# A change to a kernel

A Trainium2 kernel in raw Bass. Each change is traced through the code before it is run; then its result is given, and at the end why.

## The inputs

From the reference program:

~~~python
D_MODEL = 1024
BATCH = 1
SEQ = 512
DEPTH = 2
CHUNK = 64
MEM_LEN = 256
SGU_BLOCK = 128
A_GROUPS = 4
A_WIDTH = D_MODEL // 2
A_GROUP_DIM = A_WIDTH // A_GROUPS
POOL_WINDOWS = (2, 4, 8, 16)
B_WIDTH = D_MODEL // 2
B_GROUP_DIM = B_WIDTH // len(POOL_WINDOWS)
C_WIDTH = D_MODEL
CONV_K = 3
XATTN_HEADS = 4
XATTN_HEAD_DIM = D_MODEL // XATTN_HEADS
D_FF = ((8 * D_MODEL // 3 + 127) // 128) * 128
FFN_CONV_K = 3
LN_EPS = 1e-5
DEEPNORM_ALPHA = (2 * DEPTH) ** 0.25
DEEPNORM_BETA = (8 * DEPTH) ** -0.25
N_EVEN = (DEPTH + 1) // 2
N_ODD = DEPTH // 2
DEPTH_2 = 1
HEAD_DIM = 64
D_RWKV = 512
D_ATT = 512
D_MIX = D_RWKV + D_ATT
N_RWKV_HEADS = D_RWKV // HEAD_DIM
N_ATT_HEADS = D_ATT // HEAD_DIM
LORA_W = 64
LORA_A = 64
N_LEFT_CHUNKS = 8
BAND = (N_LEFT_CHUNKS + 1) * CHUNK
REL_CLIP = 128
N_REL = CHUNK + REL_CLIP
RMS_EPS = 1e-6
GN_EPS = 64e-5
D_SHIFT = 4 * D_RWKV + LORA_W + LORA_A
D_IN = D_SHIFT + 4 * D_ATT
_drawn_inputs = setup_inputs
def setup_inputs(seed=0):
    out = dict(first_inputs(seed))
    for name, value in second_inputs(seed + 1).items():
        if name != "x":
            out[name + "_2"] = value
    return out
def setup_inputs(seed=0):
    import zlib
    import numpy as np
    out = dict(_drawn_inputs(seed))
    spreads = {}
    factors = {'sgu_ln_g': 7.416,
     'sgu_ln_b': 8.0,
     'sgu_b': 2.964,
     'ffn_conv_b': 8.0,
     'b_ada_2': 4.616,
     'w2_2': 5.457,
     'k_k_2': 39.01,
     'k_a_2': 6.187,
     'lnx_g_2': 4.535,
     'lnx_b_2': 26.996,
     'q_norm_g_2': 8.0,
     'k_norm_g_2': 8.0,
     'rel_bias_2': 6.832}
    for name, (base, spread) in spreads.items():
        noise = np.random.default_rng([zlib.crc32(name.encode()), seed]).standard_normal(out[name].shape)
        drawn = base * np.exp(spread * noise) if base else spread * noise
        out[name] = jnp.asarray(drawn.astype(out[name].dtype))
    for name, factor in factors.items():
        out[name] = (out[name] * factor).astype(out[name].dtype)
    return out
~~~

## The kernel

This version passes the check below. Parts that the changes do not touch are left out, as marked.

~~~python
from contextlib import ExitStack
import concourse.bass as bass
from concourse import mybir
F = mybir.dt.float32
FR = mybir.dt.float32r
ALU = mybir.AluOpType
ACT = mybir.ActivationFunctionType
AX = mybir.AxisListType
P = 128
D = 1024
T = 512
DFF = 2816
ALPHA = 4.0 ** 0.25
NR = 4
NH = 5
# ... lines 16 to 29 left out
        self.sem, self.step, self.engine, self.latest = sem, step, engine, latest
        self.counted, self.values, self.n = counted, {}, 0
    def up(self, *names):
        self.n += self.step
        for name in names:
            self.values[name] = self.n
        self.latest[self.engine] = (self.sem, self.n)
        return self.sem, self.step
    def at(self, name):
        return self.sem, 1 if self.counted is None else self.counted[name]
class Banks:
# ... lines 41 to 43 left out
    def take(self, name):
        i = self.idle.pop(0)
        self.former[name], self.holder[i], self.place[name] = self.holder.get(i), name, i
        return self.tiles[i]
    def back(self, *names):
        self.idle += [self.place[name] for name in names]
    def tile(self, name):
        return self.tiles[self.place[name]]
    def vacant(self, name):
        old = self.former[name]
        if old is None or self.counted is None:
            return []
        return [self.counted[old]]
# ... lines 57 to 60 left out
def build(nc, I, out):
    with ExitStack() as ctx:
        def sb(name, shape, dt=F):
            return ctx.enter_context(nc.sbuf_tensor(name, shape, dt))
        XR = sb("XR", [P, 4, D])
        RAW = [sb(f"RAW{i}", [P, 2, 512]) for i in range(NR)]
        GB = sb("GB", [P, 2048])
# ... lines 68 to 76 left out
        with ExitStack() as operands:
            XH, XL = [operands.enter_context(nc.sbuf_tensor(name, [P, 8, T], FR)) for name in ("XH", "XL")]
            WH, WL = [[operands.enter_context(nc.sbuf_tensor(f"{name}{i}", [P, 2, 512], FR)) for i in range(NH)]
# ... lines 80 to 99 left out
            def sig(name, engine, step=1):
                if name not in sigs:
                    sigs[name] = Sig(semaphore(name), step, engine, latest, counted and counted[0][name])
                return sigs[name]
# ... lines 104 to 117 left out
def programs(nc, I, out, sig, ps, latest, XR, XH, XL, RAW, WH, WL, VH, VL, MH, ML, GB, BIG, BIGR, LATE, LATER, LAST, SCR, SCRR, CST,
# ... lines 119 to 138 left out
    chunks, first = [], {}
    def w_panels(stage, name, j, n=4):
        first[stage] = len(chunks)
# ... lines 142 to 153 left out
    def w_fast(l):
        first["ffn", l] = len(chunks)
        w = I["ffn_w_down"][l]
# ... lines 157 to 169 left out
    for l in range(2):
        if l == 0:
            for b, c0 in enumerate((512, 1024, 0)):
                w_panels(("ab", "vbu"[b]), "ab_w_in", c0 // 128)
# ... lines 174 to 208 left out
    for b in range(2):
        w_panels(("out2", b), "w_out_2", 4 * b)
    n_chunks = len(chunks)
    n_in2, n_out2 = first["in2", "k"], first["out2", 0]
    raw_of = [i % NR for i in range(n_in2)] + [i % 3 for i in range(n_chunks - n_in2)]
    half_of = [(i + 1) % NH for i in range(n_in2)] + [i % 3 for i in range(n_out2 - n_in2)] + [0, 1, 2, 0, 1, 3, 4, 2]
    def before(places, i):
        return max((j for j in range(i) if places[j] == places[i]), default=None)
    def raw(i):
        return RAW[raw_of[i]]
    def halves_of(i):
        return WH[half_of[i]], WL[half_of[i]]
    def columns(x, n=128):
        return x[:, :, :].rearrange("p a (b n) -> p (a b) n", n=n)
    w_in = [sig(f"w_in{i}", "dma", 16) for i in range(NR)]
    w_hi, w_lo = sig("w_hi", "A"), sig("w_lo", "V")
    gemm, turn = sig("gemm", "PE"), sig("turn", "PE")
# ... lines 226 to 233 stand in the diff
    ada_in = [sig(f"ada_in{i}", "dma", 16) for i in range(4)]
    kv_out = sig("kv_out", "A")
    start_v = sig("start_v", "V")
    ln_v, ln_g = sig("ln_v", "V"), sig("ln_g", "G")
    mix_pe, mix_a, mix_v, mix_g = sig("mix_pe", "PE"), sig("mix_a", "A"), sig("mix_v", "V"), sig("mix_g", "G")
# ... lines 239 to 242 left out
    sum_in = {name: [sig(f"sum_{name}{g}", "dma", 16) for g in range(2)] for name in ("t1", "t2", "t3", "t4")}
    tok_out, tok_in = sig("tok_out", "dma", 16), [sig(f"tok_in{i}", "dma", 16) for i in range(3)]
    dn_a = sig("dn_a", "A")
    made = {"hi": 0, "lo": 0, "w": 0}
    def hi_to(e, n):
        while made["hi"] < min(n, n_chunks):
            i = made["hi"]
            w = chunks[i][1]
            e.wait_ge(*w_in[raw_of[i]].at(i))
            if before(half_of, i) is not None:
                e.wait_ge(*gemm.at(("used", before(half_of, i))))
            if half_of[i] > 2 and i >= n_out2:
                e.wait_ge(*x_lo.at(("y2", 7)))
            e.activation(halves_of(i)[0][:, :, 0:w], raw(i)[:, :, 0:w], ACT.Copy).then_inc(*w_hi.up(i))
            made["hi"] += 1
    def lo_to(e, n):
        while made["lo"] < min(n, n_chunks):
            i = made["lo"]
            w = chunks[i][1]
            wh, wl = halves_of(i)
            e.wait_ge(*w_hi.at(i))
            e.tensor_tensor(wl[:, :, 0:w], raw(i)[:, :, 0:w], wh[:, :, 0:w].bitcast(F),
                            ALU.subtract).then_inc(*w_lo.up(i))
            made["lo"] += 1
    def load_to(e, n):
        while made["w"] < min(n, n_chunks):
            i = made["w"]
            if before(raw_of, i) is not None:
                e.wait_ge(*w_lo.at(before(raw_of, i)))
# ... lines 272 to 281 left out
            made["w"] += 1
    def mm3(e, o, lh, ll, rh, rl, start, stop):
        e.matmul(o, lh, rh, start=start, stop=False)
        e.matmul(o, lh, rl, start=False, stop=False)
        return e.matmul(o, ll, rh, start=False, stop=stop)
    def xa_x(kt, t):
        return XH[:, kt, 128 * t:128 * t + 128], XL[:, kt, 128 * t:128 * t + 128]
    def gemm_t(e, stage, nm, ntok=T, side=None, ready=None, order=(0, 1, 2, 3)):
        i0 = first[stage]
        bs = [ps.take((stage, m)) for m in range(nm)]
        for c in range(4):
            i = i0 + c
            wh, wl = halves_of(i)
            e.wait_ge(*w_lo.at(i))
            if ready and c == 0:
                for kt in range(2):
                    e.wait_ge(*ready(x_hi, kt))
                    for m in range(nm):
                        ms = slice(128 * m, 128 * m + 128)
                        if kt == 0:
                            for w in ps.vacant((stage, m)):
                                e.wait_ge(*w)
                        e.matmul(bs[m][:, 0:ntok], wh[:, kt, ms], XH[:, kt, 0:ntok], start=kt == 0, stop=False)
                        e.matmul(bs[m][:, 0:ntok], wl[:, kt, ms], XH[:, kt, 0:ntok], start=False, stop=False)
                    e.wait_ge(*ready(x_lo, kt))
# ... lines 307 to 309 left out
                r.then_inc(*gemm.up(("used", i)))
                continue
            for m in range(nm):
# ... lines 313 to 315 left out
                for k in range(2):
                    kt = 2 * c + k
                    if ready and m == 0:
                        e.wait_ge(*ready(x_lo, kt))
# ... lines 320 to 322 left out
                    if kt == 7:
                        r.then_inc(*gemm.up((stage, m), *[("used", i)] * (m == nm - 1)))
                    elif m == nm - 1 and k == 1:
                        r.then_inc(*gemm.up(("used", i)))
# ... lines 327 to 331 left out
    def gemm_c(e, stage, nm, side=None, per=2, each=iter(())):
        for m in range(nm):
            i = first[stage] + m
            wh, wl = [columns(w) for w in halves_of(i)]
            b = ps.take((stage, m))
            e.wait_ge(*w_lo.at(i))
            for w in ps.vacant((stage, m)):
                e.wait_ge(*w)
            for kt in range(8):
                r = mm3(e, b[:, :], wh[:, kt, :], wl[:, kt, :], XH[:, kt, :], XL[:, kt, :], kt == 0, kt == 7)
                if kt == 7:
                    r.then_inc(*gemm.up((stage, m), ("used", i)))
# ... lines 344 to 347 left out
    def keys_pe(e, l, *parts, ready=None):
        for n in parts:
            i = first["kvk", l, n]
            wh, wl = [columns(w) for w in halves_of(i)]
            b = ps.take(("kvk", l, n))
            e.wait_ge(*w_lo.at(i))
# ... lines 354 to 359 left out
            r.then_inc(*gemm.up(("kvk", l, n), ("used", i)))
            ps.back(("kvk", l, n))
    def values_pe(e, l, n):
        bs = [ps.take(("kvv", l, n, t)) for t in range(2)]
        for c in range(2):
            i = first["kvv", l, n] + c
            wh, wl = [columns(w, 256) for w in halves_of(i)]
            e.wait_ge(*w_lo.at(i))
            for t in range(2):
# ... lines 369 to 375 left out
                if c:
                    r.then_inc(*gemm.up(("kvv", l, n, t), *[("used", i)] * t))
                elif t:
                    r.then_inc(*gemm.up(("used", i)))
        ps.back(("kvv", l, n, 0), ("kvv", l, n, 1))
    def keys_act(e, l, *parts):
        for n in parts:
            hi_to(e, first["kvk", l, n] + 1)
            e.wait_ge(*gemm.at(("kvk", l, n)))
            e.activation(KT[:, n, :], ps.tile(("kvk", l, n))[:, 0:256], ACT.Copy).then_inc(
                *ps.empties(("kvk", l, n), kv_out, ("k", l, n)))
    def values_act(e, l, n):
        hi_to(e, first["kvv", l, n] + 2)
        for t in range(2):
            e.wait_ge(*gemm.at(("kvv", l, n, t)))
            e.activation(VT[:, t, 256 * n:256 * n + 256], ps.tile(("kvv", l, n, t))[:, 0:256], ACT.Copy).then_inc(
                *ps.empties(("kvv", l, n, t), kv_out, ("v", l, n, t)))
    def gemm_late(e, stage, nm, turned, order=(0, 1, 2, 3), fill=None):
        i0 = first[stage]
        bs = [ps.take((stage, m)) for m in range(nm)]
        for half in range(2):
            if half and fill:
                fill()
            e.wait_ge(*x_lo.at((turned, 2 * half + 1, 1)))
            cs = slice(256 * half, 256 * half + 256)
            for c in range(4):
                i = i0 + c
                wh, wl = halves_of(i)
                if half == 0:
                    e.wait_ge(*w_lo.at(i))
                for m in range(nm):
# ... lines 407 to 409 left out
                    for k in range(2):
# ... lines 411 to 414 left out
                        if half and kt == 7:
                            r.then_inc(*gemm.up((stage, m), *[("used", i)] * (m == nm - 1)))
                        elif half and m == nm - 1 and k == 1:
                            r.then_inc(*gemm.up(("used", i)))
# ... lines 419 to 423 left out
    def gemm_n(e, stage, xs, nc4, nt=4, final=None, ready=None, side=None):
        i0 = first[stage]
        bs = [ps.take((stage, t)) for t in range(nt)]
        cut = nc4 - 4 if final else nc4
        def part(c, t):
            i = i0 + c
            wh, wl = halves_of(i)
            if t == 0:
                e.wait_ge(*w_lo.at(i))
            if c == 0:
                for w in ps.vacant((stage, t)):
                    e.wait_ge(*w)
            for k in range(2):
                kt = 2 * c + k
                if ready and t == 0:
                    e.wait_ge(*ready(kt))
                xh, xl = xs(kt, t)
                r = mm3(e, bs[t][:, :], xh, xl, wh[:, k, :], wl[:, k, :], kt == 0, kt == 2 * nc4 - 1)
            if c == nc4 - 1:
                r.then_inc(*gemm.up((stage, t), *[("used", i)] * (t == nt - 1)))
            elif t == nt - 1:
                r.then_inc(*gemm.up(("used", i)))
        for c in range(cut):
            for t in range(nt):
                part(c, t)
                if side:
                    side()
                if c == nc4 - 1:
                    ps.back((stage, t))
        if final:
            for t in range(nt):
                for c in range(cut, nc4):
                    part(c, t)
                    if (t, c) in ((2, nc4 - 1), (3, cut + 1)):
                        final(t - 2)
                ps.back((stage, t))
    def turn_pe(e, n, t, src=None, halves=(0, 1)):
        x = XR[:, t, :] if src is None else src[:, t, :]
        for q in halves:
            b = ps.take((n, t, q))
            for w in ps.vacant((n, t, q)):
# ... lines 465 to 469 left out
    def turn_act(e, n, t, hi=XH, halves=(0, 1)):
        for q in halves:
            e.wait_ge(*turn.at((n, t, q)))
            e.activation(hi[:, 4 * q:4 * q + 4, 128 * t:128 * t + 128], k4(ps.tile((n, t, q))[:, :]),
                         ACT.Copy).then_inc(*x_hi.up((n, t, q)))
    def turn_dve(e, n, t, hi=XH, lo=XL, halves=(0, 1)):
        for q in halves:
            e.wait_ge(*x_hi.at((n, t, q)))
            e.tensor_tensor(lo[:, 4 * q:4 * q + 4, 128 * t:128 * t + 128], k4(ps.tile((n, t, q))[:, :]),
                            hi[:, 4 * q:4 * q + 4, 128 * t:128 * t + 128].bitcast(F),
                            ALU.subtract).then_inc(*ps.empties((n, t, q), x_lo, (n, t, q)))
    xt, memt, zero = big(0, 4096, 8), big(7264, 2048, 8), big(9312, 256)
    KT, VT = late(0, 2048, 8), late(2048, 2048, 2)
    rp = big(11500, 384)[0:8, :]
    wmT = big(9824, 512, 4)
    lg, lb = SCR[:, 0:512], SCR[:, 512:1024]
    sgb, pw = big(10336, 512, 4), big(10848, 512, 4)
    vt = big(2048, 2048, 4)
# ... lines 488 to 494 stand in the diff
        e.wait_ge(*x_in[i].at("x"))
        e.activation(XH[:, x_part(i), :], xt[:, x_part(i), :], ACT.Copy).then_inc(*x_hi.up(("x", i)))
    def x_lo_dve(e, i):
        e.wait_ge(*x_hi.at(("x", i)))
        e.tensor_tensor(XL[:, x_part(i), :], xt[:, x_part(i), :], XH[:, x_part(i), :].bitcast(F),
# ... lines 500 to 518 stand in the diff
                if k == 0:
                    for w in ps.vacant((n, t)):
                        e.wait_ge(*w)
                e.matmul(bs[t][:, :], xh[t], wh, start=k == 0, stop=False)
            e.wait_ge(*x_lo.at(("x", k)))
            for t in range(4):
                e.matmul(bs[t][:, :], xl[t], wh, start=False, stop=False)
# ... lines 526 to 535 stand in the diff
                    xh, xl = xa_x(2 * c + k, t)
                    r = mm3(e, bs[t][:, :], xh, xl, wh[:, k, :], wl[:, k, :], False, (c, k) == (3, 1))
                if c == 3:
                    r.then_inc(*gemm.up((n, t), *[("used", i0 + c)] * (t == 3)))
                elif t == 3:
                    r.then_inc(*gemm.up(("used", i0 + c)))
        ps.back(*[(n, t) for t in range(4)])
    def start_pe(e):
        e.wait_ge(*start_v.at("zero"))
        for _ in range(5):
            e.matmul(ps.tiles[7][:, 0:256], zero[:, 0:128], zero, start=True, stop=True)
        v_pe(e)
# ... lines 548 to 559 stand in the diff
            e.wait_ge(*mem_in[q].at("mem"))
            e.activation(MH[:, mem_part(q), :], memt[:, mem_part(q), :], ACT.Copy).then_inc(*x_hi.up(("mem", q)))
        hi_to(e, 3 + NH)
        for t in range(4):
            e.wait_ge(*gemm.at((("ab", "v"), t)))
            e.activation(vt[:, t, :], ps.tile((("ab", "v"), t))[:, :], ACT.Gelu_apprx_tanh).then_inc(
# ... lines 566 to 569 left out
        e.wait_ge(*vec_in.at("vec"))
        e.activation(ca, cc, ACT.Tanh, scale=0.5).then_inc(*c_a.up("tanh"))
        e.dma_start(rp[:, 127:319], I["rel_rev"]).then_inc(*rel_in.up("rel"))
        e.wait_ge(*start_v.at("rel"))
        e.dma_start(d_rel, rp).then_inc(*rel_out.up("rel"))
# ... lines 575 to 586 stand in the diff
            e.wait_ge(*x_hi.at(("mem", q)))
            e.tensor_tensor(ML[:, mem_part(q), :], memt[:, mem_part(q), :], MH[:, mem_part(q), :].bitcast(F),
                            ALU.subtract).then_inc(*x_lo.up(("mem", q)))
        lo_to(e, 3 + NH)
        for t in range(4):
# ... lines 592 to 606 left out
    def load_gb(e, name, g, b):
        e.dma_start(GB[:, 0:D], g.partition_broadcast(P)).then_inc(*gb_in.up())
        e.dma_start(GB[:, 1024:1024 + D], b.partition_broadcast(P)).then_inc(*gb_in.up(name))
    def start_pool(e):
        e.wait_ge(*mem_in[1].at("mem"))
        e.dma_start(lg, I["sgu_ln_g"][0].partition_broadcast(P)).then_inc(*mixw_in.up())
        e.dma_start(lb, I["sgu_ln_b"][0].partition_broadcast(P)).then_inc(*mixw_in.up())
        e.dma_start(wmT, I["sgu_w_t"]).then_inc(*mixw_in.up())
        e.dma_start(sgb, I["sgu_b"][0].partition_broadcast(P)).then_inc(*mixw_in.up())
# ... lines 616 to 628 stand in the diff
            e.dma_start(memt[:, mem_part(q), :], I["mem_t"].rearrange("p (k n) -> p k n", n=256)[:, mem_part(q), :]).then_inc(
                *mem_in[q].up("mem"))
        load_to(e, NR + 4)
        e.dma_start(CST[:, :], I["cst"]).then_inc(*cst_in.up("cst"))
        load_to(e, first["ab", "u"] + 4)
        for t in range(4):
            e.dma_start(XR[:, t, :], I["x"][0][128 * t:128 * t + 128, :]).then_inc(*xr_in.up("x"))
# ... lines 636 to 638 left out
    def norm_g_dve(e, x, n, t, nstat, g, loaded):
# ... lines 640 to 643 left out
        e.scalar_tensor_tensor(out=x, in0=x, scalar=mv[:, t, 0:1], in1=g, op0=ALU.subtract,
# ... lines 645 to 662 left out
    def out_ln_pe(e, n, ready):
# ... lines 664 to 667 left out
        gemm_n(e, (*n, 0), xa_x, 4, ready=ready)
        gemm_n(e, (*n, 1), xa_x, 4, final=behind)
# ... lines 670 to 684 left out
    def rows_ln_dve(e, n, i):
        g, b = GB[:, 0:1024], GB[:, 1024:2048]
# ... lines 687 to 727 left out
    def ab_act(e):
        hi_to(e, first["ab", "b"] + 4 + NH)
        e.wait_ge(*mix_g.at("edges"))
        for m in range(4):
            e.wait_ge(*gemm.at((("ab", "b"), m)))
            e.activation(xb[:, m, 16:528], ps.tile((("ab", "b"), m))[:, :], ACT.Copy).then_inc(
# ... lines 734 to 741 left out
        for m in range(4):
            e.wait_ge(*mix_v.at(("ya", m)))
            e.activation(XH[:, m, :], uT[:, m, :], ACT.Copy).then_inc(*x_hi.up(("ab", m)))
        for g in range(4):
            e.wait_ge(*mix_v.at(("yb", g)))
            e.activation(XH[:, 4 + g, :], pooled[:, g, :], ACT.Copy).then_inc(*x_hi.up(("ab", 4 + g)))
    def ab_dve(e):
# ... lines 749 to 755 left out
        for g in range(4):
# ... lines 757 to 768 left out
            e.scalar_tensor_tensor(out=pooled[:, g, :], in0=src[:, 16:528], scalar=1.0 / w, in1=xb[:, g, 16:528],
                                   op0=ALU.mult, op1=ALU.subtract).then_inc(*mix_v.up())
            e.tensor_tensor(edge[:, 0:w], src[:, 16:16 + w], invc[:, 0:w], ALU.mult).then_inc(*mix_v.up())
            e.wait_ge(*latest["V"])
            e.tensor_tensor(pooled[:, g, 0:w], edge[:, 0:w], xb[:, g, 16:16 + w],
                            ALU.subtract).then_inc(*mix_v.up(("pooled", g)))
        for m in range(5):
# ... lines 776 to 778 left out
            if m:
                e.wait_ge(*x_hi.at(("ab", m - 1)))
                e.tensor_tensor(XL[:, m - 1, :], uT[:, m - 1, :], XH[:, m - 1, :].bitcast(F),
                                ALU.subtract).then_inc(*x_lo.up(("ab", m - 1)))
        for g in range(5):
# ... lines 784 to 787 left out
            if g:
                e.wait_ge(*x_hi.at(("ab", 3 + g)))
                e.tensor_tensor(XL[:, 3 + g, :], pooled[:, g - 1, :], XH[:, 3 + g, :].bitcast(F),
                                ALU.subtract).then_inc(*x_lo.up(("ab", 3 + g)))
# ... lines 792 to 808 left out
    def c_act(e, turned):
# ... lines 810 to 815 left out
        for b in range(6):
            hi_to(e, first["c", b] + 4 + NH)
            if b in (0, 2):
                for m in range(4):
                    e.wait_ge(*gemm.at((("c", b), m)))
                    e.activation(ch[:, 2 * b + m, 2:514], ps.tile((("c", b), m))[:, :], ACT.Copy).then_inc(
                        *ps.empties((("c", b), m), mix_a, ("c", 2 * b + m)))
        e.wait_ge(*gemm.at((("c", 5), 3)))
        for j in range(8):
            e.wait_ge(*mix_v.at(("y", j)))
            e.activation(XH[:, j, :], cv[:, j, :], ACT.Copy).then_inc(*x_hi.up(("c", j)))
        values_act(e, 1, 1)
        keys_act(e, 1, 7)
    def c_dve(e, turned):
# ... lines 830 to 858 left out
        for j in range(8):
            e.wait_ge(*x_hi.at(("c", j)))
            e.tensor_tensor(XL[:, j, :], cv[:, j, :], XH[:, j, :].bitcast(F), ALU.subtract).then_inc(*x_lo.up(("c", j)))
# ... lines 862 to 928 left out
    def cross_act(e, l, turned):
# ... lines 930 to 939 left out
        e.wait_ge(*x_lo.at(("ab" if l == 0 else "c", 7)))
        def keys(h):
# ... lines 942 to 946 left out
            e.activation(Kh[h], KT[:, 2 * h:2 * h + 2, :], ACT.Copy).then_inc(*xa_a.up(("kh", l, h)))
        def memory(h):
            c = slice(256 * h, 256 * h + 256)
            e.wait_ge(*kv_out.at(("v", l, h, 1)))
            e.activation(Vh[:, :, c], VT[:, :, c], ACT.Copy).then_inc(*xa_a.up(("vh", l, h, 0), ("vh", l, h, 1)))
        def memory_new(n):
            hi_to(e, first["kvv", l, n] + 2)
            for t in range(2):
                e.wait_ge(*gemm.at(("kvv", l, n, t)))
                e.activation(Vh[:, t, 256 * n:256 * n + 256], ps.tile(("kvv", l, n, t))[:, 0:256], ACT.Copy).then_inc(
# ... lines 957 to 960 left out
        for b in range(2):
            hi_to(e, first["q", l, b] + 4 + NH)
            for m in range(4):
                e.wait_ge(*gemm.at((("q", l, b), m)))
                e.activation(Qh[4 * b + m], ps.tile((("q", l, b), m))[:, :], ACT.Copy).then_inc(*xa_a.up(("qh", l, 4 * b + m)))
# ... lines 966 to 983 left out
        def turns(h):
            for mt in range(2):
# ... lines 986 to 988 left out
                e.activation(PTh[h % 2][:, mt, :], ps.tile(("pt", l, h, mt))[:, :], ACT.Copy).then_inc(
                    *xa_a.up(("pt", l, h, mt)))
        def values(h):
            for d in range(2):
                e.wait_ge(*xa_pe.at(("pv", l, h, d)))
                e.activation(XH[:, 2 * h + d, :], ps.tile(("pv", l, h, d))[:, :], ACT.Copy).then_inc(
# ... lines 995 to 1007 left out
    def cross_dve(e, l, turned):
# ... lines 1009 to 1013 left out
        def keys(h):
            e.wait_ge(*xa_a.at(("kh", l, h)))
            e.tensor_tensor(Kl[h], KT[:, 2 * h:2 * h + 2, :], Kh[h].bitcast(F), ALU.subtract).then_inc(*xa_v.up(("kl", l, h)))
        def memory(h):
            c = slice(256 * h, 256 * h + 256)
            e.wait_ge(*xa_a.at(("vh", l, h, 1)))
            e.tensor_tensor(Vl[:, :, c], VT[:, :, c], Vh[:, :, c].bitcast(F), ALU.subtract).then_inc(
                *xa_v.up(("vl", l, h, 0), ("vl", l, h, 1)))
        def memory_new(n):
            c = slice(256 * n, 256 * n + 256)
            for t in range(2):
                e.wait_ge(*xa_a.at(("vh", l, n, t)))
                e.tensor_tensor(Vl[:, t, c], ps.tile(("kvv", l, n, t))[:, 0:256], Vh[:, t, c].bitcast(F),
                                ALU.subtract).then_inc(*ps.empties(("kvv", l, n, t), xa_v, ("vl", l, n, t)))
# ... lines 1028 to 1184 left out
        j, key = 2 * nb + i, (("up", l, nb), 2 + i)
# ... lines 1186 to 1242 left out
        e.tensor_tensor(hT[:, j, :], gc[i], ps.tile((("up", l, nb), i))[:, :], ALU.mult).then_inc(
            *ps.empties((("up", l, nb), i), ffn_v, ("h", l, j)))
# ... lines 1245 to 1343 left out
    def item_lo(e, l, n):
        e.wait_ge(*x_hi.at(("item", l, n)))
        hi, lo = item_home(l, n)
        e.tensor_tensor(item_view(n, lo), item_from(n), item_view(n, hi).bitcast(F), ALU.subtract).then_inc(
            *x_lo.up(("item", l, n)))
    def sums_pool(e, l, step):
        w = I["ffn_w_down"][l]
        place = {"t2": 0, "t3": 1, "t1": 2, "t4": 3}
        def part(name, g):
# ... lines 1353 to 1389 left out
    def down_pe(e, l):
        n, i0 = ("ffn", l), first["ffn", l]
# ... lines 1392 to 1394 left out
        def operand(m, at):
            hi, lo = item_home(l, m)
# ... lines 1397 to 1399 left out
        def product(key, m, at, i, k, start, stop):
            wh, wl = halves_of(i)
            xh, xl = operand(m, at)
            return mm3(e, ps.tile(key)[:, :], xh, xl, wh[:, k, :], wl[:, k, :], start, stop)
# ... lines 1404 to 1420 left out
        def part(name, q, u):
# ... lines 1422 to 1458 left out
    def down_act(e, l):
        n, i0 = ("ffn", l), first["ffn", l]
# ... lines 1461 to 1489 left out
    def down_dve(e, l):
        n, i0 = ("ffn", l), first["ffn", l]
# ... lines 1492 to 1623 left out
    B = [big(2048 * i, 2048) for i in range(6)]
    L = [late(2048 * i, 2048) for i in range(4)]
# ... lines 1626 to 1633 left out
    back_x, back_y = sig("back_x", "dma", 16), sig("back_y", "dma", 16)
# ... lines 1635 to 1858 left out
    def att_dve_run(e):
        def scores(n):
            i = n % 8
            for k in (n, n + 1):
                h, q = att_of(k)
                nk = 128 * (q + 1)
                lo, s, b = max(0, nk - 256), Sb[k % 8], ps.tile(("as", k))
# ... lines 1866 to 1913 left out
        j, key = MU[name] + m, (("in2", name), m)
# ... lines 1915 to 1921 left out
        o, key = HOME[name][m][:, 1:512], (("in2", name), m)
# ... lines 1923 to 1992 left out
        key = (("in2", name), t)
# ... lines 1994 to 2255 left out
                e.tensor_tensor(B[2], B[5], B[2], ALU.mult).then_inc(*pr_v.up("kt"))
# ... lines 2257 to 2276 left out
    both = SCR[:, 0:1024].rearrange("p (s n) -> p s n", s=2)
# ... lines 2278 to 2285 left out
    def b3(key, at=0, n=4):
# ... lines 2287 to 2301 left out
    def inverse_pe(e, t):
# ... lines 2303 to 2309 left out
        def masked(name, src):
            bs = [bank(name, par) for par in range(2)]
# ... lines 2312 to 2320 left out
        for n in range(turns):
# ... lines 2322 to 2324 left out
            if n == 1:
                bs = [bank("l", par) for par in range(2)]
# ... lines 2327 to 2336 left out
            if 2 <= n < 12 and n % 2 == 0:
                bs = [bank("ix", lv, g) for g in range(2)]
# ... lines 2339 to 2348 left out
            if 2 <= n < 12 and n % 2:
                bs = [bank("t", lv, g) for g in range(2)]
# ... lines 2351 to 2388 left out
    def inverse_act(e, t):
        turns, ka_at, nv_at = turns_of(t)
        for n in range(turns):
            lv = n // 2
            if 2 <= n < 12 and n % 2:
                for g in range(2):
# ... lines 2395 to 2400 left out
                    e.activation(o, b, ACT.Copy).then_inc(*ps.empties(("t", lv, g, t), iv_a, ("t", lv, g, t)))
            if n == nv_at:
                for name, dst in (("nv", NV[t]), ("y0", Y0[t]), ("bk", Bk[t % 2]), ("kk", Kk[t % 2])):
# ... lines 2404 to 2408 left out
                    e.activation(dst, ps.tile((name, t))[:, :], ACT.Copy).then_inc(*ps.empties((name, t), iv_a, (name, t)))
# ... lines 2410 to 2459 left out
    def state_pe(e, t):
# ... lines 2461 to 2466 left out
        for c in (2 * t, 2 * t + 1):
            pp, other = pps[c % 2], pps[1 - c % 2]
            bs = [bank(("w", par), c) for par in range(2)]
# ... lines 2470 to 2503 left out
    def state_act(e, t):
        for c in (2 * t, 2 * t + 1):
# ... lines 2506 to 2510 left out
            e.activation(Us[c % 2][pp, 0:256], ps.tile(("u", c))[pp, 0:256], ACT.Copy).then_inc(*st_a.up())
            e.activation(Us[c % 2][pp, 256:512], ps.tile(("u", c))[other, 256:512], ACT.Copy).then_inc(
# ... lines 2513 to 2599 left out
    gate = L[0][:, 1024:2048]
    xs = [B[1][:, 0:1024], B[1][:, 1024:2048], B[2][:, 0:1024], B[2][:, 1024:2048]]
    rows_out = out[0].rearrange("(a p) n -> p a n", p=P)
    o_pe, o_a, o_v = sig("o_pe", "PE"), sig("o_a", "A"), sig("o_v", "V")
    stored = sig("stored", "dma", 16)
# ... lines 2605 to 2610 left out
    def back_x_sync(e):
        e.wait_ge(*st_pe.at(("y", 7)))
        e.wait_ge(*spx.at("x"))
        e.dma_start(B[1], d_x[:, 0:2048]).then_inc(*back_x.up())
        e.dma_start(B[2], d_x[:, 2048:4096]).then_inc(*back_x.up("x"))
    def closing_pe(e):
        for n in range(8):
            if n in (2, 3):
                j = n - 2
                b = ps.take(("gate", j))
                for w in ps.vacant(("gate", j)):
                    e.wait_ge(*w)
                e.wait_ge(*o_v.at(("dg", 7)))
                for k in range(4):
                    r = e.matmul(b[:, 128 * k:128 * k + 128], ones, dg[:, 4 * j + k, :], start=True, stop=True)
                r.then_inc(*o_pe.up(("gate", j)))
                ps.back(("gate", j))
            yield
    def closing_act(e):
        for n in range(8):
            if n in (2, 3):
                j = n - 2
                e.wait_ge(*o_pe.at(("gate", j)))
                e.activation(gate[:, 512 * j:512 * j + 512], ps.tile(("gate", j))[:, :], ACT.Copy).then_inc(
                    *ps.empties(("gate", j), o_a, ("gate", j)))
            yield
    def closing_dve(e):
        e.wait_ge(*st_pe.at(("y", 7)))
        e.memset(ones, 1.0).then_inc(*o_v.up())
        for n in range(12):
            if n < 2:
                for k in range(4 * n, 4 * n + 4):
                    e.tensor_scalar(dg[:, k, :], ident, mod[:, 16 + k:17 + k], None, ALU.mult).then_inc(*o_v.up(("dg", k)))
            t = (n - 4) // 2
            ts, yT = slice(128 * t, 128 * t + 128), v4(NV[t])
# ... lines 2646 to 2655 left out
    def gated(t):
# ... lines 2657 to 2659 left out
    def out_x(kt, t):
        if t == 0 and kt < 4:
            return y0[0][:, kt, :], y0[1][:, kt, :]
        return xa_x(kt, t)
    def split_act(e, t):
# ... lines 2665 to 2667 left out
        e.activation(gated(t)[0], v4(NV[t]), ACT.Copy).then_inc(*x_hi.up(("yr", t)))
    def split_dve(e, t):
        e.wait_ge(*x_hi.at(("yr", t)))
        e.tensor_tensor(gated(t)[1], v4(NV[t]), gated(t)[0].bitcast(F), ALU.subtract).then_inc(*x_lo.up(("yr", t)))
    def half_act(e, m):
        e.wait_ge(*at_v.at(("y", m)))
        e.activation(XH[:, 4 + m, :], sga[m], ACT.Copy).then_inc(*x_hi.up(("y2", 4 + m)))
    def half_dve(e, m):
        e.wait_ge(*x_hi.at(("y2", 4 + m)))
        e.tensor_tensor(XL[:, 4 + m, :], sga[m], XH[:, 4 + m, :].bitcast(F), ALU.subtract).then_inc(*x_lo.up(("y2", 4 + m)))
    def out_dma(e, t, j):
        cs = slice(512 * j, 512 * j + 512)
        e.wait_ge(*o_v.at((t, j)))
        e.dma_start(rows_out[:, t, cs], xs[t][:, cs]).then_inc(*stored.up((t, j)))
    def out_row_dve(e, t, j):
        key, cs = (("out2", j), t), slice(512 * j, 512 * j + 512)
        x = GB[:, 512 * t:512 * t + 512]
        e.wait_ge(*gemm.at(key))
        e.wait_ge(*o_a.at(("gate", 1)))
        if j:
            e.wait_ge(*o_v.at((t, 0)))
        e.tensor_tensor(x, ps.tile(key)[:, :], gate[:, cs], ALU.mult).then_inc(*ps.empties(key, o_v, (t, j, "gated")))
# ... lines 2690 to 2695 stand in the diff
            for run in list(runs):
                if next(run, "end") == "end":
                    runs.remove(run)
            if not runs:
                return
# ... lines 2701 to 2713 left out
    def second_pe(e):
# ... lines 2715 to 2718 left out
            if n < 8:
                out_part_pe(e, n // 2, n % 2)
            elif n < 10:
                out_part_pe(e, n - 8, 2)
        for t in (2, 3):
# ... lines 2724 to 2730 stand in the diff
        for n in range(11):
            next(late, None)
            if n < 3:
                split_act(e, n + 1)
            if n in (3, 4, 5):
                half_act(e, n - 3)
            if n == 2:
                hi_to(e, n_out2 + 3)
            if n == 7:
                hi_to(e, n_out2 + 4)
# ... lines 2741 to 2749 stand in the diff
        for n in range(11):
            next(late, None)
            if n < 3:
                split_dve(e, n + 1)
            if n == 3:
# ... lines 2755 to 2757 left out
            if n == 8:
                lo_to(e, n_out2 + 4)
        half_dve(e, 3)
        lo_to(e, n_chunks - 1)
        for t in range(3):
# ... lines 2763 to 2770 stand in the diff
        dense_pool(e, rwkv(e, prep_own, tail_own, inverse_turns, state_turns, normed_pool), {"ak": behind(2, norm_qk_pool(e, 0)), "g": norm_qk_pool(e, 1)}, iter(()), iter(()))
    def out_part_pe(e, t, c):
        b = ps.tile((("out2", 0), t)) if c else ps.take((("out2", 0), t))
        i = n_out2 + c
        wh, wl = halves_of(i)
        if c == 0:
            for w in ps.vacant((("out2", 0), t)):
                e.wait_ge(*w)
            e.wait_ge(*x_lo.at(("yr", t)))
        if c >= 2:
            e.wait_ge(*x_lo.at(("y2", 2 * c + 1)))
        if t == 0:
            e.wait_ge(*w_lo.at(i))
        for k in range(2):
            kt = 2 * c + k
            xh, xl = out_x(kt, t)
            r = mm3(e, b[:, :], xh, xl, wh[:, k, :], wl[:, k, :], kt == 0, kt == 7)
        if c == 3:
            r.then_inc(*gemm.up((("out2", 0), t), *[("used", i)] * (t == 3)))
# ... lines 2790 to 2795 stand in the diff
        out_ln_pe(e, ("mix", 0), lambda kt: x_lo.at(("ab", kt)))
        for l in range(2):
            if l:
                c_pe(e, ("ffn", 0))
                out_ln_pe(e, ("mix", 1), lambda kt: x_lo.at(("c", kt)))
            cross_pe(e, l, ("mix", l))
            out_ln_pe(e, ("xa", l), lambda kt, l=l: x_lo.at(("xa", l, kt)))
# ... lines 2803 to 2834 left out
    def gpsimd(e):
# ... lines 2836 to 2838 left out
        for l in range(2):
            for name, after, g, b in (("mix", "xa", "ln_xa_g", "ln_xa_b"), ("xa", "ffn", "ln_ffn_g", "ln_ffn_b"),
# ... lines 2841 to 2865 left out
                if k < 2:
                    e.wait_ge(*ln_v.at(((name, l), 3)))
                    load_gb(e, (after, k), I[g][k], I[b][k])
# ... lines 2869 to 2916 left out
    up = inputs["ffn_w_up"].reshape(2, 4, 2, P, 2, 11, 256).transpose(0, 5, 1, 3, 2, 4, 6)
# ... lines 2918 to 2960 left out
def kernel(**inputs):
# ... lines 2962 to 2966 left out
    arrays, I = {}, {}
# ... lines 2968 to 2978 left out
    for name, a in arrays.items():
        I[name] = nc.dram_tensor(name, a.shape, _mybir.dt.from_np(a.dtype), kind="ExternalInput").ap()
# ... lines 2981 to 2984 left out
~~~

## The check

Each version is built for the chip and then run in the instruction-level simulator with its race detector on. The run must end, and the outputs must be finite and agree with the reference within bounds. A version can fail by a data race, a semaphore race, a deadlock, NaN or inf, wrong values, a read of memory that it has not written, or a refusal by the build. The simulator fills memory that was never written with NaN and refuses most reads of bytes that still belong to an earlier tile.

## Change 1, to the kernel above

~~~diff
--- before.py
+++ after.py
@@ -226,8 +226,8 @@
     x_hi, x_lo = sig("x_hi", "A"), sig("x_lo", "V")
     cst_in, vec_in = sig("cst_in", "dma", 16), sig("vec_in", "dma", 16)
     mem_in = [sig(f"mem_in{q}", "dma", 16) for q in range(2)]
-    x_in = [sig(f"x_in{i}", "dma", 16) for i in range(5)]
-    v0_in = [sig(f"v0_in{k}", "dma", 16) for k in range(2)]
+    x_in = [sig(f"x_in{i}", "dma", 16) for i in range(6)]
+    v0_in = [sig(f"v0_in{k}", "dma", 16) for k in range(4)]
     xr_in = sig("xr_in", "dma", 16)
     gb_in, mixw_in = sig("gb_in", "dma", 16), sig("mixw_in", "dma", 16)
     rel_in, rel_out, early_in = [sig(n, "dma", 16) for n in ("rel_in", "rel_out", "early_in")]
@@ -488,7 +488,7 @@
     ca = SM[:, 188:196]
     cc = VEC[:, vcol["c"]:vcol["c"] + 8]
     def x_part(i):
-        return slice(i, i + 1) if i < 2 else slice(2 * i - 2, 2 * i)
+        return slice(i, i + 1) if i < 4 else slice(2 * i - 4, 2 * i - 2)
     def mem_part(q):
         return slice(4 * q, 4 * q + 4)
     def x_hi_act(e, i):
@@ -500,19 +500,21 @@
                         ALU.subtract).then_inc(*x_lo.up(("x", i)))
     def v0_hi_act(e, k):
         e.wait_ge(*v0_in[k].at("w"))
-        e.activation(WH[half_of[0]][:, k, :], RAW[0][:, k, :], ACT.Copy).then_inc(*w_hi.up(("v0", k), *[0] * k))
-        made["hi"] = k
+        c, j = k // 2, k % 2
+        e.activation(WH[half_of[c]][:, j, :], RAW[c][:, j, :], ACT.Copy).then_inc(*w_hi.up(("v0", k), *[c] * j))
+        made["hi"] = c + j
     def v0_lo_dve(e, k):
         e.wait_ge(*w_hi.at(("v0", k)))
-        e.tensor_tensor(WL[half_of[0]][:, k, :], RAW[0][:, k, :], WH[half_of[0]][:, k, :].bitcast(F),
-                        ALU.subtract).then_inc(*w_lo.up(("v0", k), *[0] * k))
-        made["lo"] = k
+        c, j = k // 2, k % 2
+        e.tensor_tensor(WL[half_of[c]][:, j, :], RAW[c][:, j, :], WH[half_of[c]][:, j, :].bitcast(F),
+                        ALU.subtract).then_inc(*w_lo.up(("v0", k), *[c] * j))
+        made["lo"] = c + j
     def v_pe(e):
         n, i0 = ("ab", "v"), first["ab", "v"]
         bs = [ps.take((n, t)) for t in range(4)]
-        for k in range(2):
+        for k in range(4):
             xh, xl = [[x[:, k, 128 * t:128 * t + 128] for t in range(4)] for x in (XH, XL)]
-            wh, wl = [w[:, k, :] for w in halves_of(i0)]
+            wh, wl = [w[:, k % 2, :] for w in halves_of(i0 + k // 2)]
             e.wait_ge(*x_hi.at(("x", k)))
             e.wait_ge(*w_hi.at(("v0", k)))
             for t in range(4):
@@ -526,10 +528,11 @@
             e.wait_ge(*w_lo.at(("v0", k)))
             for t in range(4):
                 r = e.matmul(bs[t][:, :], xh[t], wl, start=False, stop=False)
-        r.then_inc(*gemm.up(("used", i0)))
-        for c in range(1, 4):
+            if k % 2:
+                r.then_inc(*gemm.up(("used", i0 + k // 2)))
+        for c in range(2, 4):
             wh, wl = halves_of(i0 + c)
-            e.wait_ge(*x_lo.at(("x", c + 1)))
+            e.wait_ge(*x_lo.at(("x", c + 2)))
             e.wait_ge(*w_lo.at(i0 + c))
             for t in range(4):
                 for k in range(2):
@@ -548,12 +551,11 @@
         keys_pe(e, 0, 0, ready=lambda kt: x_lo.at(("mem", kt // 4)))
         keys_pe(e, 0, 1, 2, 3, 4, 5, 6)
     def start_act(e):
-        for k in range(2):
+        for k in range(4):
             x_hi_act(e, k)
             v0_hi_act(e, k)
-        made["hi"] = 1
-        for c in range(1, 4):
-            x_hi_act(e, c + 1)
+        for c in range(2, 4):
+            x_hi_act(e, c + 2)
             hi_to(e, c + 1)
         hi_to(e, NH)
         for q in range(2):
@@ -575,12 +577,11 @@
     def start_dve(e):
         e.memset(zero, 0.0).then_inc(*start_v.up("zero"))
         e.memset(nhalf, -0.5).then_inc(*start_v.up("nhalf"))
-        for k in range(2):
+        for k in range(4):
             x_lo_dve(e, k)
             v0_lo_dve(e, k)
-        made["lo"] = 1
-        for c in range(1, 4):
-            x_lo_dve(e, c + 1)
+        for c in range(2, 4):
+            x_lo_dve(e, c + 2)
             lo_to(e, c + 1)
         lo_to(e, NH)
         for q in range(2):
@@ -616,13 +617,14 @@
         e.dma_start(pw, I["pool_w"][0].rearrange("g c d -> c g d")).then_inc(*mixw_in.up("mixw"))
         e.dma_start(VEC[:, :], I["vec"]).then_inc(*vec_in.up("vec"))
     def start_sync(e):
-        xs_in, w = I["x_t"].rearrange("p (k n) -> p k n", n=T), I["ab_w_in"][4]
-        for k in range(2):
+        xs_in = I["x_t"].rearrange("p (k n) -> p k n", n=T)
+        for k in range(4):
+            c, j = k // 2, k % 2
             e.dma_start(xt[:, x_part(k), :], xs_in[:, x_part(k), :]).then_inc(*x_in[k].up("x"))
-            e.dma_start(RAW[0][:, k, :], w[:, 512 * k:512 * k + 512]).then_inc(*v0_in[k].up("w"))
-        made["w"] = 1
-        for c in range(1, 4):
-            e.dma_start(xt[:, x_part(c + 1), :], xs_in[:, x_part(c + 1), :]).then_inc(*x_in[c + 1].up("x"))
+            e.dma_start(RAW[c][:, j, :], I["ab_w_in"][4 + c][:, 512 * j:512 * j + 512]).then_inc(*v0_in[k].up("w"))
+        made["w"] = 2
+        for c in range(2, 4):
+            e.dma_start(xt[:, x_part(c + 2), :], xs_in[:, x_part(c + 2), :]).then_inc(*x_in[c + 2].up("x"))
             load_to(e, c + 1)
         for q in range(2):
             load_to(e, NR + q)
@@ -2690,6 +2692,17 @@
         e.wait_ge(*back_x.at("x"))
         e.wait_ge(*o_v.at((t, j, "gated")))
         e.tensor_tensor(xs[t][:, cs], xs[t][:, cs], x, ALU.add).then_inc(*o_v.up((t, j)))
+    def out_end_dve(e, q):
+        key = (("out2", 1), 3, q)
+        cs = slice(512 + 256 * q, 768 + 256 * q)
+        x = GB[:, 1536 + 256 * q:1792 + 256 * q]
+        e.wait_ge(*gemm.at(key))
+        e.wait_ge(*o_a.at(("gate", 1)))
+        e.wait_ge(*o_v.at((3, 0)))
+        e.tensor_tensor(x, ps.tile(key)[:, 0:256], gate[:, cs], ALU.mult).then_inc(*o_v.up((3, 1, q, "gated")))
+        e.wait_ge(*back_x.at("x"))
+        e.wait_ge(*o_v.at((3, 1, q, "gated")))
+        e.tensor_tensor(xs[3][:, cs], xs[3][:, cs], x, ALU.add).then_inc(*o_v.up((3, 1, q)))
     def in_turns(*runs):
         runs = list(runs)
         while True:
@@ -2724,7 +2737,7 @@
             out_part_pe(e, t, 2)
         for t in range(4):
             out_part_pe(e, t, 3)
-        gemm_n(e, ("out2", 1), out_x, 4, final=lambda t: None)
+        out_end_pe(e)
     def second_act(e):
         late = behind(4, att_act_run(e))
         dense_act(e, rwkv(e, prep_act, tail_act, inverse_act, state_act, normed_act), {"ak": behind(2, norm_qk_act(e, 0)), "g": norm_qk_act(e, 1)}, late, closing_act(e))
@@ -2741,9 +2754,13 @@
         half_act(e, 3)
         hi_to(e, n_chunks)
         for j in range(2):
-            for t in range(4):
+            for t in range(4 - j):
                 out_dma(e, t, j)
-        e.wait_ge(*stored.at((3, 1)))
+        for q in range(2):
+            cs = slice(512 + 256 * q, 768 + 256 * q)
+            e.wait_ge(*o_v.at((3, 1, q)))
+            e.dma_start(rows_out[:, 3, cs], xs[3][:, cs]).then_inc(*stored.up((3, 1, q)))
+        e.wait_ge(*stored.at((3, 1, 1)))
     def second_dve(e):
         late = behind(4, att_dve_run(e))
         dense_dve(e, rwkv(e, prep_dve, tail_dve, inverse_dve, state_dve, normed_dve), {"ak": behind(2, norm_qk_dve(e, 0)), "g": norm_qk_dve(e, 1)}, late, closing_dve(e))
@@ -2763,8 +2780,10 @@
             out_row_dve(e, t, 0)
         lo_to(e, n_chunks)
         out_row_dve(e, 3, 0)
-        for t in range(4):
+        for t in range(3):
             out_row_dve(e, t, 1)
+        for q in range(2):
+            out_end_dve(e, q)
     def second_pool(e):
         prep_pool(e)
         mask_pool(e)
@@ -2790,6 +2809,23 @@
             ps.back((("out2", 0), t))
         elif t == 3:
             r.then_inc(*gemm.up(("used", i)))
+    def out_end_pe(e):
+        n = ("out2", 1)
+        parts = [(n, 0), (n, 1), (n, 2), (n, 3, 0), (n, 3, 1)]
+        for part in parts:
+            b, t = ps.take(part), part[1]
+            for w in ps.vacant(part):
+                e.wait_ge(*w)
+            for cs in (slice(256 * part[2], 256 * part[2] + 256) if t == 3 else slice(0, 512),):
+                for kt in range(8):
+                    i = first[n] + kt // 2
+                    wh, wl = halves_of(i)
+                    if t == 0:
+                        e.wait_ge(*w_lo.at(i))
+                    xh, xl = out_x(kt, t)
+                    r = mm3(e, b[:, 0:cs.stop - cs.start], xh, xl, wh[:, kt % 2, cs], wl[:, kt % 2, cs], kt == 0, kt == 7)
+                r.then_inc(*gemm.up(part))
+        ps.back(*parts)
     def tensor(e):
         start_pe(e)
         ab_pe(e)
~~~

### Trace

1. The hunks in order.
 - Semaphores: `x_in` grows from 5 to 6 and `v0_in` from 2 to 4.
 - `x_part`: single k-tiles for i < 4, pairs for i = 4 and 5.
 - `v0_hi_act`, `v0_lo_dve`: chunk c = k//2, row j = k%2, over `RAW[c]`, `WH/WL[half_of[c]]`, and `made`.
 - `v_pe`: four fine steps over chunks 0 and 1, `used` increments inside the loop, then chunks 2 and 3.
 - `start_act`, `start_dve`, `start_sync`: loops changed to match.
 - New `out_end_dve`: GB columns 1536:2048, `gate`, `xs[3]`, `o_v`.
 - `second_pe`: `gemm_n` for ("out2", 1) gives way to `out_end_pe`.
 - `second_act`: eight stores become nine, with `stored` names (3,1,q).
 - `second_dve`: three rows, then two half rows.
 - New `out_end_pe`: five PSUM banks and five `gemm` increments.

2. Does `x_part` cover the eight k-tiles exactly once? i = 0, 1, 2, 3 gives 0:1, 1:2, 2:3, 3:4. i = 4 gives slice(4, 6) and i = 5 gives slice(6, 8). The loaders use k = 0..3, then `c + 2` for c = 2, 3, which is i = 4, 5. ACT and DVE use the same indices. Each `x_in[i]` receives one DMA of 16 and one full wait, which is the Trainium skill's rule that only the full 16 means all data landed. Closed.

3. Weights. k = 0, 1 load `I["ab_w_in"][4]`, columns 0:512 and 512:1024, into `RAW[0]`. k = 2, 3 load `[5]` into `RAW[1]`. The stage was registered with `c0 // 128` = 512//128 = 4 for "v" and four panels. The next c0 is 1024, base 8, so panels 4..7 belong to v and chunk 1 should be panel 5. The body of `w_panels` is left out; the spacing of the bases agrees with this. `raw_of[1]` = 1 and `half_of` gives 1 and 2 for chunks 0 and 1, so the literal `RAW[c]` agrees with `raw(i)`.

4. Bookkeeping of `made`. ACT: k = 0 sets hi 0, k = 1 sets 1, k = 2 sets 1, k = 3 sets 2. Then `hi_to(e, 3)` converts chunk 2 and `hi_to(e, 4)` chunk 3. DVE is the same. Sync sets `made["w"] = 2`, and `load_to(e, 3)` and `load_to(e, 4)` load chunks 2 and 3. No chunk is loaded or converted twice, and dropping `made["hi"] = 1` loses nothing.

5. Are the names 0 and 1 still signalled? `*[c] * j` attaches name 0 at k = 1 and name 1 at k = 3. On `w_lo`, ("v0",0..3) are 1..4, so name 0 = 2 and name 1 = 4. The load of chunk 4 into `RAW[0]` waits `w_lo.at(0)` = 2, which follows both DVE subtractions of RAW[0]; each of those waited for ACT's copy of the same row. Chunk 5 into `RAW[1]` waits 4, after both rows of RAW[1]. `w_in1` has its first increment at chunk 5, and `at(5)` is taken from counted values, so nothing expects an increment for chunk 1. Closed.

6. `v_pe` by hand. At k = 0: wait x_hi, w_hi, vacancy of four banks, then xh·wh with start=True; wait x_lo, xl·wh; wait w_lo, xh·wl. At k = 1 the same with start=False, and the last matmul increments ("used", 0). At k = 2: `halves_of(i0 + 1)`, row 0. At k = 3: row 1, incrementing ("used", 1). Then c = 2 waits x_lo ("x", 4) and `w_lo.at(2)` and reads kt 4, 5. c = 3 waits ("x", 5) and reads kt 6, 7, with stop at (3, 1). All eight kt are accumulated three times per bank, with one start per bank. PE does the four tokens in one stream, so `used` is attached to the last reader; matmuls complete in program order by the Trainium skill's TensorE page.

7. Reuse of the halves: chunk 5 goes to `half_of[5]` = 1, whose former is chunk 0; `hi_to` waits ("used", 0). Chunk 6 goes to half 2, former chunk 1, waiting ("used", 1). Both names exist. Could the start block? Sync waits on nothing before chunk 4, ACT only on DMAs until chunk 5, DVE on DMAs through ACT, and PE on both. No cycle.

8. Does anything depend on ("x", 4) having been the last part? `vt = big(2048, 2048, 4)` overlays `xt` from kt 4 upward. ACT writes vt after `gemm.at((("ab","v"), t))`, which comes after PE waited x_lo ("x", 5), hence after the DVE's last read of xt. Closed for the printed user. Uses in left-out lines cannot be judged.

9. `out_end_pe`, banks. Five takes occur before `ps.back(*parts)`, where `gemm_n` took four. Is there a fifth bank? `ps.tiles[7]` shows at least eight. `out_part_pe` at c = 3 gives back ("out2",0),t for t = 0..3, which already makes four idle. The fifth depends on the attention and rwkv banks having been returned, in left-out lines; the gate banks are returned in `closing_pe`. If the idle list holds eight, pop(0) gives four older banks, then the bank of (("out2",0), 0). `vacant` makes PE wait for that holder's emptying.

10. Can that wait cycle? The emptying is DVE's `out_row_dve(e, 0, 0)` multiply, `ps.empties(key, o_v, (0, 0, "gated"))`. It needs `gemm` for ("out2",0),0 and the gate, both already issued on their engines. It stands before `lo_to(e, n_chunks)`. Even the emptying of row (3,0) comes after only `lo_to(n_chunks)`, whose last chunk uses half 2 and needs ("used", n_out2 + 2), issued by `out_part_pe(e, 3, 2)` before `out_end_pe`. No cycle.

11. Operands of `out_end_pe`. Parts 0..2: cs = 0:512, bank columns 0:512, one bank. `part[2]` is evaluated only if t == 3. Part (n,3,0): cs 0:256; part (n,3,1): cs 256:512, each written to columns 0:256 of its own bank. The moving width is 256, and `values_pe` produces tiles of the same width. `i = first[n] + kt // 2` with row kt % 2 walks all four chunks, and t = 0 waits `w_lo` for each, so later parts are covered by PE order. Stationary operands come from `out_x`, as in the call replaced, with the same readiness already established by `out_part_pe` (y2 waits for kt ≥ 4, ("yr", t) for the others).

12. The ("used", i) names for out2,1 are gone. Who waits? `before(half_of, i)` for the final eight halves [0,1,2,0,1,3,4,2] names only chunks up to n_out2 + 2 or earlier stages. Chunks n_out2 + 4..7 have no successor. Closed.

13. PSUM hazards at the end. DVE reads part (n,3,0) while PE writes (n,3,1): separate banks, so no collision under the bank × quadrant rule. A single shared bank would have collided; two takes avoid that. `out_end_dve` uses plain `o_v.up` rather than `ps.empties`. Is the emptying needed? Only a later `take` of those banks would look it up, and `out_end_pe` is the last call printed in `second_pe`. The body of `empties` is left out, and no printed line demands an entry for every bank.

14. `out_end_dve` arithmetic. key (("out2",1),3,q) equals PE's (n,3,q). x is GB 1536:1792 or 1792:2048, inside the slot row (3,0) used; `o_v.at((3, 0))` is the completion of that row's add, so the overwrite is ordered. The two q slots are disjoint. `gate[:, cs]` with cs 512:768 or 768:1024 matches output columns and W columns 0:256 or 256:512 of the second half. The multiply is followed by a wait on its own ("gated") value before the add reads x, which answers the skill's warning about same-engine read after write. One PSUM input only, output in SBUF. `back_x` is waited before xs[3] is read.

15. Stores. j = 0: t = 0..3; j = 1: `range(4 - j)` = 0..2; then two DMAs after `o_v.at((3,1,q))`. Rows 3, columns 512:768 and 768:1024: full coverage, no overlap. Nine increments of 16 total 144, and `stored.at((3, 1, 1))` = 144. As the waited value is the full total, no intermediate fill can satisfy it. No printed line still asks for `stored` or `o_v` name (3, 1), which no longer exists.

16. Weighing. No fault is found in printed lines. The riskiest access is PE writing the fifth bank at the end, ordered by `for w in ps.vacant(part)` against row (0,0)'s multiply. Next is the early reload of RAW[1], ordered by `w_lo.at(1)`. Residual risk lies in left-out lines: the idle bank count, the semaphore total (three more), and the `w_panels` layout. The forecast is a pass.

Verdict before the run: it passes the check (chance of passing: 90 in 100).

### Result

The version passed the check. It also gave the right result on a Trainium2 chip.

## Why change 1 passed

A near version failed with a data race:

~~~text
PsumBankConflict: PSUM bank conflict (core 0): DVE READ(ps3) and the earlier PE WRITE(ps3) both use PSUM bank 3, partitions 0-31, and nothing orders them: the earlier instruction is PE instruction #9769 and engine DVE is only synchronized with PE instructions through #9749.
Prior Instruction I-11347 :  PE Matmult out=[dt.float32@ps3_set+256:[[512, 128], [1, 256]]] in=[dt.float32r@WL2_set+256:[[1024, 128], [1, 256]], dt.float32r@XH_set+3456:[[4096, 128], [1, 128]]] start_tensor_calc=False stop_tensor_calc=False tile_size=(128, 128) tile_position=(0, 0) 
[cut]
~~~

From that version to this one:

~~~diff
--- before.py
+++ after.py
@@ -2694,11 +2694,11 @@
         e.tensor_tensor(xs[t][:, cs], xs[t][:, cs], x, ALU.add).then_inc(*o_v.up((t, j)))
     def out_end_dve(e, q):
-        key, at = (("out2", 1), 3), slice(256 * q, 256 * q + 256)
+        key = (("out2", 1), 3, q)
         cs = slice(512 + 256 * q, 768 + 256 * q)
         x = GB[:, 1536 + 256 * q:1792 + 256 * q]
-        e.wait_ge(*gemm.at((("out2", 1), 3, q)))
+        e.wait_ge(*gemm.at(key))
         e.wait_ge(*o_a.at(("gate", 1)))
         e.wait_ge(*o_v.at((3, 0)))
-        e.tensor_tensor(x, ps.tile(key)[:, at], gate[:, cs], ALU.mult).then_inc(*o_v.up((3, 1, q, "gated")))
+        e.tensor_tensor(x, ps.tile(key)[:, 0:256], gate[:, cs], ALU.mult).then_inc(*o_v.up((3, 1, q, "gated")))
         e.wait_ge(*back_x.at("x"))
         e.wait_ge(*o_v.at((3, 1, q, "gated")))
@@ -2812,9 +2812,10 @@
     def out_end_pe(e):
         n = ("out2", 1)
-        bs = [ps.take((n, t)) for t in range(4)]
-        for t in range(4):
-            for w in ps.vacant((n, t)):
+        parts = [(n, 0), (n, 1), (n, 2), (n, 3, 0), (n, 3, 1)]
+        for part in parts:
+            b, t = ps.take(part), part[1]
+            for w in ps.vacant(part):
                 e.wait_ge(*w)
-            for cs in (slice(0, 512),) if t < 3 else (slice(0, 256), slice(256, 512)):
+            for cs in (slice(256 * part[2], 256 * part[2] + 256) if t == 3 else slice(0, 512),):
                 for kt in range(8):
                     i = first[n] + kt // 2
@@ -2823,10 +2824,7 @@
                         e.wait_ge(*w_lo.at(i))
                     xh, xl = out_x(kt, t)
-                    r = mm3(e, bs[t][:, cs], xh, xl, wh[:, kt % 2, cs], wl[:, kt % 2, cs], kt == 0, kt == 7)
-                if t < 3:
-                    r.then_inc(*gemm.up((n, t)))
-                else:
-                    r.then_inc(*gemm.up((n, 3, cs.start // 256)))
-        ps.back(*[(n, t) for t in range(4)])
+                    r = mm3(e, b[:, 0:cs.stop - cs.start], xh, xl, wh[:, kt % 2, cs], wl[:, kt % 2, cs], kt == 0, kt == 7)
+                r.then_inc(*gemm.up(part))
+        ps.back(*parts)
     def tensor(e):
         start_pe(e)
~~~

The weak point is the split last tile of ("out2", 1). PE finishes columns 0:256, and DVE multiplies them while PE already computes columns 256:512. The near version took one bank for `(n, 3)`. DVE waited only for `gemm.at((("out2", 1), 3, q))`, so at q = 0 it read `ps3` while PE wrote `ps3_set+256`.

The message fits these lines. `XH_set+3456` is 6·512 + 384, so kt = 6 and t = 3. The operands WL2 and XH mark the second matmul of `mm3`, which is the 20th of the second half. 9749 + 20 = 9769, so DVE was synchronised exactly through the end of the first half.

The deciding rule comes from the message and the Trainium skill's PSUM page: engines must be ordered per bank × quadrant, and disjoint columns do not help.

Here `parts` holds `(n, 3, 0)` and `(n, 3, 1)`. Each gets its own `ps.take(part)` with no `back` between them, and DVE reads `ps.tile(key)[:, 0:256]` under the same key. The halves therefore lie in different banks.

A reused bank is guarded by `for w in ps.vacant(part)`. The start of the kernel holds too: for chunks 0 and 1 `w_lo` is raised at each row, but the chunk's own name is given only at the second row, and ("used", i) is raised once per chunk, after the second row.

The trace in hindsight. The forecast was right. Step 13 decided it: "separate banks, so no collision", and it named the single shared bank that the near version's run shows failing. Steps 5 to 7 closed the reordered start, and steps 10 and 15 the bank wait and the total of 9 × 16 = 144. Steps 3, 8, 9 and 13 leaned on left-out lines: the panel layout, other users of `xt`, the count of idle banks and the body of `empties`. The simulator pass settles for this build that no race or deadlock arises from them; the chip result shows right output there.

To carry over. When a PSUM result is split by columns so that DVE can read one part while PE computes the next, check that the parts lie in different banks (or quadrants), because a semaphore per column range does not order access to a shared bank.
